# A change to a kernel

A Trainium2 kernel in raw Bass. Each change is traced through the code before it is run; then its result is given, and at the end why.

## The inputs

From the reference program:

~~~python
D_MODEL = 1024
BATCH = 1
SEQ = 1024
DEPTH = 1
D_MIX = D_MODEL
RWKV_HEAD = 64
RWKV_HEADS = 8
RWKV_WIDTH = RWKV_HEADS * RWKV_HEAD
DECAY_LORA = 64
ICLR_LORA = 64
GATE_LORA = 128
MLA_HEADS = 8
MLA_NOPE = 64
MLA_ROPE = 32
MLA_V = 64
MLA_WIDTH = MLA_HEADS * MLA_V
Q_LORA = 384
KV_LORA = 256
ROPE_BASE = 10000.0
ATTN_BLOCK = 128
D_FF = 4 * D_MODEL
ALPHA = (2 * DEPTH) ** 0.25
BETA = (8 * DEPTH) ** -0.25
LN_EPS = 1e-5
RMS_EPS = 1e-6
GN_EPS = 64e-5
RWKV_SPLITS = [RWKV_WIDTH, RWKV_WIDTH, RWKV_WIDTH, DECAY_LORA, ICLR_LORA, GATE_LORA]
MLA_SPLITS = [Q_LORA, KV_LORA, MLA_ROPE]
RWKV_COLS = sum(RWKV_SPLITS)
MLA_COLS = sum(MLA_SPLITS)
IN_COLS = RWKV_COLS + MLA_COLS
kernel_name = "hymba_rwkv7_mla_deepnorm_layer"
_drawn_inputs = setup_inputs
def setup_inputs(seed: int = 0) -> dict:
    key = jax.random.key(seed)
    ks = jax.random.split(key, 26)
    f32 = jnp.float32
    nrm = lambda k, shape, s: jax.random.normal(k, shape, f32) * s
    L = DEPTH
    x = jax.random.normal(ks[0], (BATCH, SEQ, D_MODEL), f32)
    offset = jax.random.randint(ks[1], (BATCH, 1), 0, 4096, dtype=jnp.int32)
    positions = (offset + jnp.arange(SEQ, dtype=jnp.int32)[None, :]).astype(jnp.int32)
    return {
        "x": x,
        "positions": positions,
        "w_in": nrm(ks[2], (L, D_MODEL, IN_COLS), D_MODEL ** -0.5),
        "shift_mu": jax.random.uniform(ks[3], (L, RWKV_COLS), f32),
        "decay_w0": jax.random.uniform(ks[4], (L, RWKV_WIDTH), f32, -5.0, 1.0),
        "decay_w2": nrm(ks[5], (L, DECAY_LORA, RWKV_WIDTH), 0.1),
        "iclr_a0": nrm(ks[6], (L, RWKV_WIDTH), 0.5),
        "iclr_a2": nrm(ks[7], (L, ICLR_LORA, RWKV_WIDTH), 0.1),
        "gate_g2": nrm(ks[8], (L, GATE_LORA, RWKV_WIDTH), GATE_LORA ** -0.5),
        "k_k": 0.85 + nrm(ks[9], (L, RWKV_WIDTH), 0.05),
        "k_a": 1.0 + nrm(ks[10], (L, RWKV_WIDTH), 0.05),
        "r_k": nrm(ks[11], (L, RWKV_HEADS, RWKV_HEAD), 0.1),
        "lnx_g": 1.0 + nrm(ks[12], (L, RWKV_WIDTH), 0.1),
        "lnx_b": nrm(ks[13], (L, RWKV_WIDTH), 0.01),
        "q_norm_g": 1.0 + nrm(ks[14], (L, Q_LORA), 0.1),
        "w_uq": nrm(ks[15], (L, Q_LORA, MLA_HEADS * (MLA_NOPE + MLA_ROPE)), Q_LORA ** -0.5),
        "kv_norm_g": 1.0 + nrm(ks[16], (L, KV_LORA), 0.1),
        "w_ukv": nrm(ks[17], (L, KV_LORA, MLA_HEADS * (MLA_NOPE + MLA_V)), KV_LORA ** -0.5),
        "w_out": nrm(ks[18], (L, D_MIX, D_MODEL), BETA * D_MIX ** -0.5),
        "ln1_g": 1.0 + nrm(ks[19], (L, D_MODEL), 0.1),
        "ln1_b": nrm(ks[20], (L, D_MODEL), 0.01),
        "w_ffn1": nrm(ks[21], (L, D_MODEL, D_FF), D_MODEL ** -0.5),
        "w_ffn2": nrm(ks[22], (L, D_FF, D_MODEL), BETA * D_FF ** -0.5),
        "ln2_g": 1.0 + nrm(ks[23], (L, D_MODEL), 0.1),
        "ln2_b": nrm(ks[24], (L, D_MODEL), 0.01),
    }
def setup_inputs(seed=0):
    import zlib
    import numpy as np
    out = dict(_drawn_inputs(seed))
    spreads = {}
    factors = {'decay_w2': 5.632,
     'k_k': 61.592,
     'k_a': 17.667,
     'lnx_g': 8.275,
     'lnx_b': 64.0,
     'q_norm_g': 8.0,
     'kv_norm_g': 7.917,
     'ln1_b': 5.671,
     'ln2_b': 5.711}
    for name, (base, spread) in spreads.items():
        noise = np.random.default_rng([zlib.crc32(name.encode()), seed]).standard_normal(out[name].shape)
        drawn = base * np.exp(spread * noise) if base else spread * noise
        out[name] = __import__('jax').numpy.asarray(drawn.astype(out[name].dtype))
    for name, factor in factors.items():
        out[name] = (out[name] * factor).astype(out[name].dtype)
    return out
~~~

## The kernel

This version passes the check below. Parts that the changes do not touch are left out, as marked.

~~~python
from contextlib import ExitStack
import numpy as np
import concourse.bass as bass
from concourse import mybir
ALU = mybir.AluOpType
ACT = mybir.ActivationFunctionType
F32 = mybir.dt.float32
F32R = mybir.dt.float32r
I32 = mybir.dt.int32
AX_X = mybir.AxisListType.X
P = 128
D = 1024
S = 1024
KT = D // P
TT = S // P
HALF = 512
NH = 8
HD = 64
ROPE = 32
RW = NH * HD
RT = RW // P
# ... lines 22 to 27 left out
LN_EPS, RMS_EPS, GN_EPS = 1e-5, 1e-6, 64e-5
CH = 64
NC_ = S // CH
# ... lines 31 to 36 stand in the diff
C_KK = C_A0 + RT
C_KA = C_KK + RT
C_RK = C_KA + RT
# ... lines 40 to 50 left out
class Steps:
    def __init__(self, sem):
        self.sem, self.base, self.n = sem, 0, 0
    def on(self, eng):
        self.eng, self.base, self.n = eng, self.base + self.n, 0
        return self
    def mark(self, ins):
        ins.then_inc(self.sem, 1)
        self.n += 1
        return self.n
    def wait(self, n=None):
        self.eng.wait_ge(self.sem, self.base + (self.n if n is None else n))
    def enter(self, trip, per):
        self.start, self.per = self.base + self.n, per
        self.base, self.n = self.start + trip * per, 0
    def leave(self, trips):
        assert self.n == self.per, f"the body marks {self.n} steps"
        self.base, self.n = self.start + trips * self.per, 0
# ... lines 69 to 71 left out
    def at(self, name, kb, shape, dtype=F32):
        return self.nc.alloc_sbuf_tensor_at(name, shape, dtype, offset=BASE + int(kb * KB))
def sems(nc, ctx, *names):
    return [ctx.enter_context(nc.semaphore(n)) for n in names]
def project3(nc, outs, w_hi, w_lo, r_hi, r_lo, tiles):
    for kt in range(tiles):
# ... lines 78 to 82 left out
def split2(nc, dve, raw, hi, lo, hi_sem, count, lo_sem):
    nc.vector.tensor_copy(hi, raw).then_inc(hi_sem, 1)
    dve.wait_ge(hi_sem, count)
    nc.vector.tensor_tensor(lo, raw, hi.bitcast(F32), ALU.subtract).then_inc(lo_sem, 1)
# ... lines 87 to 96 left out
        last = nc.tensor.matmul(out[:, c, tt, :], square[:, tt * P:(tt + 1) * P], ones_block[:, 0:P:HD],
                                start=True, stop=True)
# ... lines 99 to 113 left out
def input_projection(nc, mem, k, t, x, w_in, positions):
# ... lines 115 to 120 left out
    hT, cols, ident, ps = k.hT, k.cols, k.ident, k.ps
# ... lines 122 to 148 left out
    kk = mem.at("kk_tile", 30, [P, NC_, CH])
# ... lines 150 to 159 left out
    Z, A_, W, X = 4, 6, 6, 4
    SUM_BANK = (0, 0, 2, 2)
    pe32, sw32, rot64 = slice(64, 96), slice(96, 128), slice(64, 128)
    own = (slice(0, 64), slice(64, P))
# ... lines 164 to 169 left out
    flat = lambda b: ps[:, b:b + 2, :].rearrange("p b n -> p (b n)")
# ... lines 171 to 176 left out
    with ExitStack() as ctx:
# ... lines 178 to 204 left out
        def _(sp):
            sp.dma_start(ident[:], k.d_ident).then_inc(consts_in, 16)
# ... lines 207 to 214 left out
            sp.dma_start(pos[:], positions.to_broadcast([P, S])).then_inc(pos_in, 16)
# ... lines 216 to 241 left out
            for n in range(TRIPS):
# ... lines 243 to 249 left out
                if 0 < c <= RT:
                    sp.wait_ge(keys_decayed, c)
                    sp.dma_start(k.kk_d[:, c - 1, :], all_of(kk)).then_inc(kk_out, 16)
# ... lines 253 to 259 left out
                if n == FIRST_C:
                    sp.wait_ge(rotated, 1)
                    for j in range(4):
                        for i, part in enumerate((pe32, sw32)):
                            sp.dma_start(k.trig_d[i, 32 * j:32 * j + 32, :], trig[part, :]).then_inc(trig_out, 16)
# ... lines 265 to 289 left out
        def _(pe):
            mm = nc.tensor.matmul
# ... lines 292 to 399 left out
        def _(act):
# ... lines 401 to 427 left out
            def rates(c):
# ... lines 429 to 440 left out
                A(all_of(beta[c % 2]), flat(A_), ACT.Sigmoid, bias=cols[:, C_A0 + c:C_A0 + c + 1]).then_inc(rate_done, 1)
# ... lines 442 to 469 left out
            for n, (_, _, _, width) in enumerate(LATENTS):
                act.wait_ge(sum_mm, n + 1)
                act.wait_ge(init, 2)
                A(root[n][:], flat(4 + 2 * n), ACT.Sqrt, scale=1.0 / width, bias=rms_eps[:]).then_inc(rooted, 1)
# ... lines 474 to 515 left out
        def _(dve):
# ... lines 517 to 524 left out
            def mix(j, n):
# ... lines 526 to 528 left out
                V.scalar_tensor_tensor(dst, flat(2 * j)[:, 0:S - 1], cols[:, C_MU + slab:C_MU + slab + 1], dst,
                                       ALU.mult, ALU.add).then_inc(h_mixed[j], 1)
            def angles_a():
# ... lines 532 to 535 left out
                step.wait()
                step.mark(V.tensor_scalar(a, a, col(C_FREQ), None, ALU.mult))
                step.wait()
                step.mark(V.tensor_scalar(u, a, 1.0 / PI2, MAGIC, ALU.mult, ALU.add))
                step.wait()
                step.mark(V.tensor_scalar(u, u, MAGIC, None, ALU.subtract))
                step.wait()
                step.mark(V.scalar_tensor_tensor(a, u, -C1, a, ALU.mult, ALU.add))
            def angles_b():
                a, u = trig[rot64, :], turns[rot64, :]
                for c in (C2, C3):
                    step.wait()
                    step.mark(V.scalar_tensor_tensor(a, u, -c, a, ALU.mult, ALU.add))
                step.wait()
                step.mark(V.tensor_scalar(a, a, PI_BELOW, -PI_BELOW, ALU.min, ALU.max))
                step.wait()
                step.mark(V.scalar_tensor_tensor(turns[pe32, :], trig[pe32, :], -1.0, trig[pe32, :], ALU.mult, ALU.max))
                step.wait()
                V.tensor_scalar(trig[pe32, :], turns[pe32, :], -1.0, float(np.pi / 2), ALU.mult, ALU.add)\
                    .then_inc(sin_in, 1)
            def add_squares():
                for j in range(2):
                    dve.wait_ge(h_mixed[j], 3)
                for n, (_, tiles, _, _) in enumerate(LATENTS):
                    dve.wait_ge(squared, n + 1)
                    for c in range(1, tiles):
                        if c > 1:
                            step.wait()
# ... lines 564 to 567 left out
            def rotate_key():
                dve.wait_ge(sin_out, 1)
                step.mark(V.tensor_scalar(trig[rot64, :], trig[rot64, :], cols[rot64, C_SIGN:C_SIGN + 1], None, ALU.mult))
                step.wait()
                step.mark(V.tensor_tensor(key_rot[pe32, :], hT[pe32, T_PE, :], trig[pe32, :], ALU.mult))
                step.mark(V.tensor_tensor(turns[pe32, :], hT[sw32, T_PE, :], trig[sw32, :], ALU.mult))
                step.wait()
                V.tensor_tensor(key_rot[pe32, :], key_rot[pe32, :], turns[pe32, :], ALU.add).then_inc(rotated, 1)
            def invert(n):
                dve.wait_ge(rooted, n + 1)
                step.mark(V.reciprocal(root[n][:], root[n][:]))
            def normalise(n):
                step.wait()
# ... lines 581 to 590 left out
            def key_norm(c):
                dve.wait_ge(keys_rooted, c + 1)
                step.mark(V.tensor_scalar(norm[:, c, :, :], norm[:, c, :, :], 1e-12, None, ALU.max))
                step.wait()
                V.reciprocal(norm[:, c, :, :], norm[:, c, :, :]).then_inc(norm_done, 1)
            def decay_sum(c):
# ... lines 597 to 602 left out
                step.wait()
                step.mark(V.memset(chunked(reset[:])[:, :, 0:1], 0.0))
                step.wait()
                V.tensor_tensor_scan(all_of(cum), reset[:], all_of(logw), 0.0, ALU.mult, ALU.add).then_inc(cum_done, 1)
            def keys(c):
# ... lines 608 to 619 left out
            def decay_keys(c):
                dve.wait_ge(decayed, 2 * c + 1)
                dve.wait_ge(beta_done, c + 1)
                V.tensor_tensor(kk[:, :, 1:CH], kk[:, :, 1:CH], decay[:, :, 0:CH - 1], ALU.mult).then_inc(keys_decayed, 1)
            def mask_low(c):
# ... lines 625 to 630 left out
                V.tensor_tensor(low[:], chunked(flat(X)), strict, ALU.mult).then_inc(low_ready, 1)
            def later_rests():
                for n, (raw, hi, lo) in enumerate((k.w_rot, k.w_key)):
                    dve.wait_ge(up_hi, n + 1)
                    V.tensor_tensor(lo[:], raw[:], hi[:].bitcast(F32), ALU.subtract).then_inc(up_lo, 1)
            def value_rest():
                dve.wait_ge(val_hi, 1)
                raw, hi, lo = k.w_val
# ... lines 639 to 648 left out
            V.tensor_scalar(keep[:], cols[:, C_MU:C_MU + SLABS], -1.0, 1.0, ALU.mult, ALU.add).then_inc(keep_done, 1)
# ... lines 650 to 672 left out
        def _(pool):
            G = nc.gpsimd
            def widen(c):
# ... lines 676 to 678 left out
                G.tensor_copy(out, src).then_inc(wide_done, 1)
            def blend(c):
                pool.wait_ge(key_rate, c + 1)
                pool.wait_ge(kk_done, c + 1)
                G.tensor_tensor(hT[:, T_K + c, :], hT[:, T_K + c, :], rate[:], ALU.mult).then_inc(blend_done, 1)
            def undecay_beta(c):
                pool.wait_ge(decayed, 2 * c + 2)
                pool.wait_ge(beta_done, c + 1)
                G.tensor_tensor(beta[c % 2][:], beta[c % 2][:], undecay[:], ALU.mult).then_inc(beta_ready, 1)
# ... lines 688 to 691 left out
def mla(nc, mem, k, t):
    input_projection(nc, mem, k, t, *k.layer_in)
    hT, ident, ones, ps = k.hT, k.ident, k.ones, k.ps
    ym_hi, ym_lo = k.ym_hi, k.ym_lo
    lat_hi, lat_lo = k.lat_hi, k.lat_lo
    SETS = 3
    v_all = mem.at("v_all", 118, [P, TT, NH // 2, 3, HD])
    q_hi = [mem.at(f"q_hi{z}", 142 + 16 * z, [P, S], F32R) for z in range(SETS)]
    q_lo = [mem.at(f"q_lo{z}", 146 + 16 * z, [P, S], F32R) for z in range(SETS)]
    k_hi = [mem.at(f"k_hi{z}", 150 + 16 * z, [P, S], F32R) for z in range(SETS)]
    k_lo = [mem.at(f"k_lo{z}", 154 + 16 * z, [P, S], F32R) for z in range(SETS)]
    probs = [mem.at(f"probs{n}", 70 + 4 * n, [P, S]) for n in range(3)]
    w_nope = (k.w_nope_raw, mem.at("w_nope_hi", 197, [P, QLT, NH, HD], F32R),
              mem.at("w_nope_lo", 106, [P, QLT, NH, HD], F32R))
    w_val = k.w_val
# ... lines 707 to 713 stand in the diff
    k.first_decay, k.first_undecay, k.first_kd, k.first_rd = (
        mem.at(n, 86 + j, [P, RT, CH]) for j, n in enumerate(("decay_0", "undecay_0", "k_undecayed_0", "r_decayed_0")))
# ... lines 716 to 718 left out
    blocks = lambda x, c: x.rearrange("(c n e) -> c n e", c=NB, n=P)[c][:, 0:SB * CH]\
        .rearrange("n (i j) -> n i j", j=CH)[:, :, 0:SB]
# ... lines 721 to 723 left out
    stage_hi = [mem.at(f"stage_hi{j}", 54 + 8 * j, [P, S], F32R) for j in range(2)]
    stage_lo = [mem.at(f"stage_lo{j}", 58 + 8 * j, [P, S], F32R) for j in range(2)]
    k.att_v, k.att_sum = mem.at("att_v", 203, [P, HALF]), mem.at("att_sum", 205, [P, HALF])
# ... lines 727 to 738 stand in the diff
                             for n, rows in (("nope", HD), ("rope", ROPE), ("kn", HD)))
    clear_parts = [rows[a:min(a + P, rows.shape[0]), :]
                   for rows in (x.rearrange("(a d) -> a d", d=HALF) for x in (k.inv_d, k.inv_t_d))
                   for a in range(0, rows.shape[0], P)]
    A, O = (0, 1), (6, 7)
    T = ((2, 3), (4, 5))
    PAIRS = ((4, 5), (6, 7), (2, 3))
    flat = lambda pair, rows=slice(0, P): ps[rows, pair[0]:pair[0] + 2, :].rearrange("p b n -> p (b n)")
# ... lines 747 to 750 left out
    S_ORDER = list(range(TT - 1, -1, -1))
    LATE = {1: ("nope", 2), 2: ("key", 2), 3: ("nope", 3), 4: ("key", 3)}
    TURNS = {0: (7, 6), 1: (5, 4), 2: (3, 2), 3: (1, 0), 4: (None, "m")}
# ... lines 754 to 759 stand in the diff
             ("nope", 1), ("key", 1))
    EARLY = 2
    PLACE = {name: (n % 3, n // 3) for n, name in enumerate(FRONT)}
    made_by = lambda name: PLACE[name][1] + (PLACE[name][0] >= EARLY)
    STAGED = (("key", 0), ("nope", 0), ("rope", 0), ("nope", 1), ("key", 1), LATE[1], LATE[2], ("rope", 1), LATE[3], LATE[4])
# ... lines 765 to 792 left out
        names = [name for name, _ in TAKES]
        return sum(b in banks for _, banks in TAKES[:names.index(what)])
# ... lines 795 to 802 stand in the diff
        late_made, rot_out, turn_in, turned, rot_sum, staged_hi, staged_lo, values_taken = sems(
            nc, ctx, "b_late_made", "b_rot_out", "b_turn_in", "b_turned", "b_rot_sum", "b_staged_hi", "b_staged_lo",
            "b_values_taken")
        stage_out = sems(nc, ctx, "b_stage_out0", "b_stage_out1")
# ... lines 807 to 812 stand in the diff
        st_ready, exp_done, pv_done, o_read, y_ready, y_split, y_moved = sems(
            nc, ctx, "b_st_ready", "b_exp_done", "b_pv_done", "b_o_read", "b_y_ready", "b_y_split", "b_y_moved")
        block = ctx.enter_context(nc.Block())
        @block.sync
        def _(sp):
# ... lines 818 to 833 left out
            def load(h):
# ... lines 835 to 837 left out
                sp.wait_ge(st_ready, TT * (h - SETS + 1))
                for n, (q, kk) in enumerate(((q_hi, k_hi), (q_lo, k_lo))):
                    for dst, src in ((q[z][0:HD, :], nope_d[n][HD * h:HD * (h + 1), :]),
                                     (q[z][HD:HD + ROPE, :], rope_d[n][ROPE * h:ROPE * (h + 1), :]),
                                     (kk[z][0:HD, :], key_d[n][HD * h:HD * (h + 1), :])):
                        sp.dma_start(dst.bitcast(F32), src).then_inc(set_in[z], 16)
            turn(0)
            sp.dma_start(causal[:], t["causal"]).then_inc(causal_in, 16)
# ... lines 846 to 850 left out
            turn(1)
            for name in STAGED[3:5]:
# ... lines 853 to 859 stand in the diff
            for h in range(NH - 1):
                if h + 1 in LATE:
                    leaves(LATE[h + 1])
                if h == 1:
                    leaves(("rope", 1))
                if h + SETS < NH:
                    load(h + SETS)
                if h == 4:
                    for j in range(2):
                        sp.wait_ge(stage_out[j], moved(STAGED[len(STAGED) - 2 + j]))
                    sp.wait_ge(late_made, len(LATE))
                    for dst, src in ((hT[:, T_K:T_K + RT, :], k.key_d), (hT[:, T_R:T_R + RT, :], k.r_d),
                                     (k.kk_all[:], k.kk_d)):
# ... lines 873 to 879 stand in the diff
                    sp.wait_ge(solve_done, 1 + NB)
                    for c in range(NB):
                        sp.dma_start(blocks(k.inv_t_d, c), solve[:, c, :, :]).then_inc(x_out, 16)
                        sp.dma_start(blocks(k.inv_d, c), solved[c][:]).then_inc(x_out, 16)
                if h >= 5:
                    sp.wait_ge(st_ready, TT * (h + 1))
                    dst, src = ((k.cum_all, k.cum_d), (k.beta_all, k.beta_d))[h - 5]
                    sp.dma_start(dst[:], src).then_inc(reloaded, 16)
                if h == 6:
                    sp.wait_ge(x_out, 32 * NB)
                    for x, dst in zip((k.inv_t_d, k.inv_d, k.low_d), k.first_tiles):
                        for p in range(2):
                            own = slice(64 * p, 64 * p + 64)
# ... lines 893 to 897 left out
                if h == 2:
                    sp.wait_ge(zeros_out, 16 * len(clear_parts))
                    sp.wait_ge(late_made, len(LATE))
                sp.wait_ge(y_split, 2 * h + 2)
# ... lines 902 to 905 left out
            sp.wait_ge(y_moved, 64 * (NH - 2))
            sp.wait_ge(reloaded, 16 * 5)
            sp.wait_ge(small_in, 16 * 5)
            sp.wait_ge(first_in, 16 * 6)
        @block.tensor
        def _(pe):
            mm = nc.tensor.matmul
# ... lines 913 to 944 left out
            def rows_out(h):
                for b in range(2):
                    pe.wait_ge(a_free[b], FREES[b] * h)
                    pe.wait_ge(row_ready[b], h)
            def late_item(h):
                rows_out(h)
                PRODUCT[LATE[h][0]](LATE[h][1], A).then_inc(late_made, 1)
            def take(h, what, b):
                if FREES[b] * h + nth(what, b) > 0:
                    pe.wait_ge(a_free[b], FREES[b] * h + nth(what, b))
# ... lines 955 to 963 left out
            def s_item(h, qt):
                z = h % SETS
                if qt == S_ORDER[0]:
                    set_ready(h)
                    if h in LATE:
                        pe.wait_ge(staged_lo, STAGE[LATE[h]][1] + 1)
                    elif h:
                        rows_out(h)
                q = q_hi[z][0:96, qt * P:(qt + 1) * P]
# ... lines 973 to 984 stand in the diff
                    if b == 0:
                        pe.wait_ge(m_ready, h + 1)
                    for n in range(4):
                        last = mm(ps[0:1, b, n * P:(n + 1) * P], top_r[:, 4 * b + n:4 * b + n + 1], ident_r[:],
                                  start=True, stop=True)
                    last.then_inc(item[b], 1)
            def st(h, kt):
                g, z, i = kt % 2, h % SETS, TT * h + kt
                if i >= 2:
                    pe.wait_ge(exp_done, i - 1)
# ... lines 995 to 997 left out
                for b in range(2):
                    lo = max(kt * P, b * HALF)
                    if lo >= (b + 1) * HALF:
                        continue
# ... lines 1002 to 1015 stand in the diff
                for b in range(2):
                    lo = max(kt * P, b * HALF)
                    if lo >= (b + 1) * HALF:
                        continue
                    last = mm(ps[:, O[b], lo - b * HALF:HALF], pair[:, 64 * (h % 2):64 * (h % 2) + P],
                              probs[kt % 3][:, lo:(b + 1) * HALF], start=kt == 0, stop=kt == (3, 7)[b])
                last.then_inc(pv_done, 1)
            def sweep(h, more):
                turns = LATE_TURNS if h + 1 in LATE else TURNS
                def turn(what):
                    if what is None or not more:
# ... lines 1027 to 1029 left out
                    elif what == "m":
# ... lines 1031 to 1036 left out
                    if kt >= 1:
                        pv(h, kt - 1)
                    turn(turns.get(kt, (None, None))[1])
# ... lines 1040 to 1046 stand in the diff
                for qt in qts:
                    s_item(0, qt)
                if name:
                    front(name)
            m_item(0)
            pe.wait_ge(ones_set, 1)
            for name in FRONT[-3:]:
                left(name)
            for h in range(NH):
                sweep(h, h < NH - 1)
        @block.scalar
        def _(act):
# ... lines 1059 to 1066 left out
            def stage_product(name):
# ... lines 1068 to 1071 left out
                A_(stage_hi[j][:], flat(PAIRS[pair]), ACT.Copy).then_inc(staged_hi, 1)
            def stage_late(h):
                j = stage_free(LATE[h])
                act.wait_ge(late_made, h)
                A_(stage_hi[j][:], flat(A), ACT.Copy).then_inc(staged_hi, 1)
# ... lines 1077 to 1080 left out
            def rotary_out(i):
# ... lines 1082 to 1087 left out
                A_(rot_raw[:], flat(PAIRS[pair]), ACT.Copy).then_inc(rot_out, 1)
# ... lines 1089 to 1095 left out
            def row(h):
                act.wait_ge(item[0], USES[0] * (h + 1))
                A_(q_hi[h % SETS][ONE, 0:HALF], ps[0:1, A[0], :], ACT.Copy).then_inc(row_ready[0], 1)
            def sweep(h, more):
                late = h + 1 in LATE
                for kt in range(TT):
                    act.wait_ge(st_ready, TT * h + kt + 1)
                    if TT * h + kt >= 3:
                        act.wait_ge(pv_done, TT * h + kt - 2)
                    A_(probs[kt % 3][:, kt * P:S], flat(T[kt % 2])[:, kt * P:S], ACT.Exp, scale=SCALE)\
                        .then_inc(exp_done, 1)
                    if late and kt == 0:
                        stage_late(h + 1)
                    if h == 1 and kt == 2:
                        stage_rope(1)
                    if more and kt == (6 if late else 5):
                        row(h + 1)
                    if not more and kt == 5:
                        act.wait_ge(reloaded, 16 * 5)
                        act.wait_ge(x_out, 32 * NB)
                        A_(k.first_decay[:], k.cum_all[:, :, 0:CH], ACT.Exp, scale=-EXP_M05)
                        A_(k.first_undecay[:], k.cum_all[:, :, 0:CH], ACT.Exp, scale=EXP_M05).then_inc(first_exps, 1)
# ... lines 1118 to 1131 left out
            for i, table in enumerate((cos4, sin4)):
                act.dma_start(table[:], k.trig_d[i]).then_inc(turns_in, 16)
# ... lines 1134 to 1148 left out
        def _(dve):
            step = k.dve_steps.on(dve)
            V = nc.vector
            def rotate(i):
                dve.wait_ge(turns_in, 32)
# ... lines 1154 to 1158 left out
                V.tensor_tensor(rope_a[:], rope_a[:], rope_b[:], ALU.add).then_inc(rot_sum, 1)
            def rest(name, banks=None):
                j, n = STAGE[name]
                dve.wait_ge(staged_hi, n + 1)
                src = rope_a[:] if name[0] == "rope" else flat(banks or PAIRS[PLACE[name][0]])
                V.tensor_tensor(stage_lo[j][:], src, stage_hi[j][:].bitcast(F32), ALU.subtract).then_inc(staged_lo, 1)
            def maxima(h, qts):
                for qt in qts:
# ... lines 1167 to 1173 stand in the diff
                step.mark(V.tensor_tensor(top[:], tops[:, 0, :], tops[:, 1, :], ALU.max))
                step.wait()
                V.tensor_scalar(top_r[:], top[:], -1.0, None, ALU.mult).then_inc(m_ready, 1)
                if between:
                    rest(between)
                dve.wait_ge(item[1], USES[1] * (h + 1))
                V.tensor_copy(q_hi[h % SETS][ONE, HALF:S], ps[0:1, A[1], :]).then_inc(row_ready[1], 1)
            def invert(h, n):
                cut = slice(P * n, P * (n + 1))
                dve.wait_ge(o_read, h + 1)
                V.reciprocal(k.att_sum[:, cut], k.att_sum[:, cut]).then_inc(inverted, 1)
            for z in range(SETS):
                step.mark(V.tensor_copy(k_hi[z][pe32, :], k.key_rot[pe32, :]))
            dve.wait_ge(nope_hi, 1)
            V.tensor_tensor(w_nope[2][:], w_nope[0][:], w_nope[1][:].bitcast(F32), ALU.subtract).then_inc(nope_split, 1)
            rest(("key", 0))
            step.wait()
            for z in range(SETS):
                last = V.tensor_tensor(k_lo[z][pe32, :], k.key_rot[pe32, :], k_hi[z][pe32, :].bitcast(F32), ALU.subtract)
            last.then_inc(key_ready, 1)
# ... lines 1194 to 1237 stand in the diff
        @block.gpsimd
        def _(pool):
            G = nc.gpsimd
            def head_leaves(h):
                pool.wait_ge(inverted, 4 * (h + 1))
                if h:
                    pool.wait_ge(y_moved, 64 * h)
                G.tensor_tensor(k.att_out[:], k.att_v[:], k.att_sum[:], ALU.mult).then_inc(y_ready, 1)
                pool.wait_ge(y_ready, h + 1)
                G.tensor_tensor(k.att_hi[:], k.att_out[:], ones[:, 0:1].to_broadcast([P, HALF]), ALU.mult)\
                    .then_inc(y_split, 1)
# ... lines 1249 to 1255 stand in the diff
                last = G.memset(q_lo[z][ONE, :].bitcast(F32), 0.0)
            last.then_inc(consts_set, 1)
            pool.wait_ge(consts_set, 1)
            G.memset(v_all[:, :, :, 1, :].rearrange("p t i d -> p (t i) d"), 1.0).then_inc(ones_set, 1)
            pool.wait_ge(turns_in, 32)
# ... lines 1261 to 1263 left out
            G.tensor_tensor(rope_a[:], rot_raw[:], cos4[:], ALU.mult).then_inc(turned, 1)
            pool.wait_ge(turn_in, P * 2)
            G.tensor_tensor(rope_b[:], rope_b[:], sin4[:], ALU.mult).then_inc(turned, 1)
            pool.wait_ge(turned, 4)
            G.tensor_tensor(rope_a[:], rope_a[:], rope_b[:], ALU.add).then_inc(rot_sum, 1)
            step = k.pool_steps.on(pool)
            def solve_steps(js):
                for j in js:
                    shape = [P, NB, j, SB - 1 - j]
                    part = outer[:, :, 0:j * (SB - 1 - j)].rearrange("p c (a b) -> p c a b", a=j)
                    step.mark(G.tensor_tensor(part, solve[:, :, 0:j, j:j + 1].to_broadcast(shape),
                                              solve[:, :, j:j + 1, j + 1:SB].to_broadcast(shape), ALU.mult))
                    step.wait()
                    rest = solve[:, :, 0:j, j + 1:SB]
                    step.mark(G.tensor_tensor(rest, rest, part, ALU.add))
                    step.wait()
            for h in range(NH - 2):
                head_leaves(h)
                if h == 0:
                    pool.wait_ge(solve_in, 16 * NB)
# ... lines 1284 to 1286 left out
                if h == 4:
# ... lines 1288 to 1290 left out
                    pool.wait_ge(late_made, len(LATE))
                    for c in range(NB):
                        G.tensor_copy(solved[c][:], solve[:, c, :, :].rearrange("p a b -> p b a")).then_inc(solve_done, 1)
# ... lines 1294 to 1298 left out
        at = tt % 4 * P
        last = nc.tensor.matmul(outs[tt // 4][:, at:at + P], wide[:, tt * P:(tt + 1) * P], ident[:], start=True, stop=True)
    return last
SB = 32
NB = RT * 16 // SB
# ... lines 1304 to 1306 left out
    k.later, k.w_out = t["gate_g2"], t["w_out"]
def rwkv_chunks(nc, mem, k):
    ident, ps = k.ident, k.ps
    hT, cum, kk_all, beta, mask, merge = k.hT, k.cum_all, k.kk_all, k.beta_all, k.mask, k.own_merge
    at = [118.0]
    def new(name, shape, dtype=F32, copies=1):
# ... lines 1313 to 1329 left out
    bk_tok = new("bk_tok", [P, 2, RT, CH], copies=2)
# ... lines 1331 to 1334 left out
    rhs = new("rhs", tile)
    state_sum = new("state_sum", tile)
# ... lines 1337 to 1343 stand in the diff
    Y0 = RT
    cols = lambda c: slice(c * CH, (c + 1) * CH)
    view = lambda bank, n=RT, at=0: ps[:, bank, at * CH:(at + n) * CH].rearrange("p (c n) -> p c n", n=CH)
    now = lambda m: slice(m * CH, (m + 1) * CH)
    with ExitStack() as ctx:
# ... lines 1349 to 1360 left out
        def _(sp):
            def values(n):
                part = slice(n * S // 4, (n + 1) * S // 4)
                sp.dma_start(hT[:, T_V:T_V + RT, part], k.v_d[:, :, part]).then_inc(v_in[n], 16)
            values(0)
            for m in range(1, NC_):
                if m >= 3:
                    sp.wait_ge(sa_mm, m - 2)
                if m == 3:
                    for n in range(1, 4):
                        values(n)
                    sp.dma_start(k.gate[:], k.later).then_inc(gate_in, 16)
# ... lines 1373 to 1382 left out
        def _(pe):
            mm = nc.tensor.matmul
# ... lines 1385 to 1505 left out
        def _(act):
# ... lines 1507 to 1533 left out
            A(k.att_sum[own[0], :], ps[own[0], B_BKT, :], ACT.Copy).then_inc(sums_left, 1)
            A(k.att_v[own[0], :], ps[own[1], B_BKT, :], ACT.Copy).then_inc(values_left, 1)
# ... lines 1536 to 1549 left out
        def _(dve):
# ... lines 1551 to 1563 left out
            def state_out(n):
                dve.wait_ge(s_mm, n + 1)
                step.mark(V.tensor_tensor(state_sum[:], state[n % 2][:], view(B_SA), ALU.add))
                step.wait()
                if n >= 1:
                    dve.wait_ge(y_mm, n)
                V.tensor_tensor(state[1 - n % 2][:], state_sum[:],
# ... lines 1571 to 1577 stand in the diff
                dve.wait_ge(scores_mm, m + 1)
                if m >= 2:
                    dve.wait_ge(y_mm, m - 1)
                both = mask[:].rearrange("p (o n) -> p o n", o=1).to_broadcast([P, RT, P])
                until = mask[:, CH:P].rearrange("p (o n) -> p o n", o=1).to_broadcast([P, RT, CH])
# ... lines 1583 to 1585 left out
            def invert_sums(n):
                part = slice(P * n, P * (n + 1))
# ... lines 1588 to 1590 left out
            def last_head_split(n):
                rows, tile = slice(HD, P), RT - 1
                if n == 0:
                    step.wait()
                    step.mark(V.tensor_tensor(k.att_out[:], k.att_v[:], k.att_sum[:], ALU.mult))
                elif n == 1:
                    step.wait()
                    step.mark(V.tensor_copy(k.att_hi[:], k.att_out[:]))
                    step.wait()
                else:
                    src, part = slice(64 * (n - 2), 64 * (n - 1)), slice((n - 2) * HALF, (n - 1) * HALF)
# ... lines 1602 to 1604 left out
            V.tensor_copy(k.att_sum[own[1], :], ps[own[0], B_V, :]).then_inc(sums_left, 1)
            V.tensor_copy(k.att_v[own[1], :], ps[own[1], B_V, :]).then_inc(values_left, 1)
            V.tensor_scalar(centre[:], k.eye[:], -1.0 / HD, None, ALU.add).then_inc(centred, 1)
# ... lines 1608 to 1626 left out
        def _(pool):
            G = nc.gpsimd
# ... lines 1629 to 1635 left out
def layer_norm_stats(nc, dve, step, rows, stats, mean_var):
    a = step.mark(nc.vector.bn_stats(stats[:, 0, :], rows[:, 0:HALF]))
    step.mark(nc.vector.bn_stats(stats[:, 1, :], rows[:, HALF:D]))
    step.wait()
# ... lines 1640 to 1644 left out
def mix_ffn(nc, mem, k, t, out):
    ps, x1, ident = k.ps, k.x1, k.ident
# ... lines 1647 to 1649 left out
    LO, HI = slice(0, HALF), slice(HALF, S)
# ... lines 1651 to 1701 left out
    def pieces(tag, *spec):
        made, where = [], {}
        for i, (names, raw, hi, lo) in enumerate(spec):
            shape = [P, len(names), HALF]
# ... lines 1706 to 1777 left out
    with ExitStack() as ctx:
# ... lines 1779 to 1808 left out
        def _(sp):
# ... lines 1810 to 1819 left out
            sp.dma_start(gain1[:], t["ln"][0:1, :].to_broadcast([P, D])).then_inc(rows_in, 16)
            sp.dma_start(bias1[:], t["ln"][1:2, :].to_broadcast([P, D])).then_inc(rows_in, 16)
# ... lines 1822 to 1921 left out
        def _(pe):
# ... lines 1923 to 2091 left out
            for u in range(PLAIN, NU):
                for name in ORDER:
# ... lines 2094 to 2098 left out
                    elif n >= 8:
                        before, j = divmod(n - 8, 7)
# ... lines 2101 to 2303 left out
        def _(dve):
# ... lines 2305 to 2307 left out
            def w_low(u, i):
                raw, hi, lo = wset(u)[0][i]
# ... lines 2310 to 2324 left out
            def invert(h):
                dve.wait_ge(gn_root, h + 1)
                V.reciprocal(scale[:, :, 4 * h:4 * h + 4, :], scale[:, :, 4 * h:4 * h + 4, :]).then_inc(gn_scaled, 1)
# ... lines 2328 to 2425 left out
            def low_t(n, kt):
                src = {1: b12_raw[:, kt, :], 2: xt_raw[:, kt, :], 3: t3_raw[:, kt, :], 4: xt_raw[:, HK + kt, :]}[n]
                hi, lo = (x_hi[:, kt, HI], x_lo[:, kt, HI]) if n == 1 else (t_hi[n][:, kt, :], t_lo[n][:, kt, :])
# ... lines 2429 to 2530 left out
            def base(n):
                dve.wait_ge(read2, 4)
                for h in range(2):
                    if n < 2:
                        at, part = xo[:, 4 + 2 * h:6 + 2 * h, (HI, LO)[n]], u3_all[h][:]
                    else:
                        at, part = xo[:, 2 * h:2 * h + 2, LO], p1_all[:, 2 * h:2 * h + 2, :]
# ... lines 2538 to 2580 left out
        def _(pool):
            G = nc.gpsimd
# ... lines 2583 to 2654 left out
            def add(i):
# ... lines 2656 to 2671 left out
    mem = Memory(nc)
# ... lines 2673 to 2675 left out
    k.ident = mem.at("ident", 0, [P, P])
# ... lines 2677 to 2683 left out
    k.kk = mem.at("kk", 191, [P, RT, S])
# ... lines 2685 to 2691 left out
    k.merge = mem.at("merge", 153, [P, 12, P], I32)
# ... lines 2693 to 2708 left out
        k.ps = ctx.enter_context(nc.psum_tensor("banks", [P, 8, HALF], F32))
# ... lines 2710 to 2717 left out
def lay_out(i):
# ... lines 2719 to 2722 left out
    last = np.concatenate([np.zeros((D, HD), np.float32), pe, pe[:, swap]], axis=1)
# ... lines 2724 to 2741 left out
    merge = [(same & (rc // b % 2 == 1) & (cc // b == rc // b - 1)) for b in (1, 2, 4, 8, 16, 32)]
    merge = np.stack([m for mm in merge for m in (mm, mm.T)], axis=1).astype(np.int32)
# ... lines 2744 to 2767 left out
~~~

## The check

Each version is built for the chip and then run in the instruction-level simulator with its race detector on. The run must end, and the outputs must be finite and agree with the reference within bounds. A version can fail by a data race, a semaphore race, a deadlock, NaN or inf, wrong values, a read of memory that it has not written, or a refusal by the build. The simulator fills memory that was never written with NaN and refuses most reads of bytes that still belong to an earlier tile.

## Change 1, to the kernel above

~~~diff
--- before.py
+++ after.py
@@ -31,6 +31,7 @@
 EXP_M05 = float(np.exp(-0.5))
 SCALE = float((HD + ROPE) ** -0.5)
 NEG = -1.0e30
+TALLEST = 3.0e38
 C_MU = 0
 C_W0 = C_MU + SLABS
 C_A0 = C_W0 + RT
@@ -707,7 +708,7 @@
     solve = mem.at("solve", 82, [P, NB, SB, SB])
     solved = [mem.at(f"solved{c}", kb, [P, SB, SB]) for c, kb in enumerate((18, 34))]
     outer = mem.at("outer", 30, [P, NB, 256])
-    k.own_merge = mem.at("own_merge", 111, [P, 12, CH], I32)
+    k.own_merge = mem.at("own_merge", 111, [P, 1, CH], I32)
     k.eye = mem.at("eye", 114, [P, CH])
     k.mask = mem.at("mask", 114.25, [P, P])
     k.first_tiles = [mem.at(n, 115 + j, [P, RT, CH]) for j, n in enumerate(("inverse_t_0", "inverse_0", "low_t_0"))]
@@ -727,12 +728,13 @@
     k.att_out = mem.at("att_out", 191, [P, HALF])
     k.att_hi, k.att_lo = mem.at("att_hi", 193, [P, HALF], F32R), mem.at("att_lo", 195, [P, HALF], F32R)
     causal = mem.at("causal", 1.5, [P, P])
-    causal_r = mem.at("causal_r", 2, [P, P], F32R)
+    ceiling = mem.at("ceiling", 2, [P, P])
+    later = mem.at("later_keys", 112, [P, HALF])
     ident_r = mem.at("ident_r", 2.5, [P, P], F32R)
     top = mem.at("row_max", 3, [P, TT])
     tops = mem.at("row_max_parts", 3.25, [P, 2, TT])
     top_r = mem.at("neg_row_max_r", 3.125, [P, TT], F32R)
-    zeros = mem.at("zeros", 112, [P, HALF])
+    zeros = mem.at("zeros", 190, [P, HALF // 2])
     own_hi = mem.at("own_hi", 197, [P, HALF], F32R)
     dram = lambda name, shape: nc.dram_tensor(name, shape, F32, kind="Internal").ap()
     nope_d, rope_d, key_d = ([dram(f"{n}_d{j}", [NH * rows, S]) for j in range(2)]
@@ -754,6 +756,8 @@
     LATE_TURNS = {0: ("late", None), 1: (None, 7), 2: (6, 5), 3: (4, 3), 4: (2, 1), 5: (0, None), 6: (None, "m")}
     TAKES = [(qt, (0, 1) if qt >= TT // 2 else ((TT - 1 - qt) % 2,)) for qt in S_ORDER] + [("m", (0, 1))]
     BANKS = dict(TAKES)
+    BESIDE = ((7, 6), (5, 4), (3, 2), (1, 0), (None, None), (None, None), (None, None), (None, None))
+    BESIDE_LATE = ((None, None), (None, 7), (6, 5), (4, 3), (2, 1), (0, None), (None, None), (None, None))
     USES = [sum(b in banks for _, banks in TAKES) for b in range(2)]
     FREES = [n - 1 for n in USES]
     FRONT = (("rot", 0), ("key", 0), ("value", 0), ("value", 1), ("nope", 0), ("value", 2), ("rot", 1), ("value", 3),
@@ -795,8 +799,8 @@
     with ExitStack() as ctx:
         solve_in, solve_done, x_out, small_in, first_in = sems(
             nc, ctx, "b_solve_in", "b_solve_done", "b_x_out", "b_small_in", "b_first_in")
-        causal_in, key_ready, causal_rr, ones_set, consts_set, zeroed, zeros_out, turns_in, reloaded = sems(
-            nc, ctx, "b_causal_in", "b_key_ready", "b_causal_r", "b_ones_set", "b_consts_set", "b_zeroed",
+        causal_in, key_ready, ident_rr, ones_set, consts_set, zeroed, zeros_out, turns_in, reloaded = sems(
+            nc, ctx, "b_causal_in", "b_key_ready", "b_ident_r", "b_ones_set", "b_consts_set", "b_zeroed",
             "b_zeros_out", "b_turns_in", "b_reloaded")
         nope_hi, nope_split = sems(nc, ctx, "b_nope_hi", "b_nope_split")
         made = sems(nc, ctx, "b_made0", "b_made1", "b_made2")
@@ -807,6 +811,7 @@
         set_in = sems(nc, ctx, "b_set_in0", "b_set_in1", "b_set_in2")
         m_ready, inverted, first_exps, head0_in = sems(
             nc, ctx, "b_m_ready", "b_inverted", "b_first_exps", "b_head0_in")
+        later_set, ceiling_set, bounded = sems(nc, ctx, "b_later_set", "b_ceiling_set", "b_bounded")
         item = sems(nc, ctx, "b_item0", "b_item1")
         a_free = sems(nc, ctx, "b_a_free0", "b_a_free1")
         row_ready = sems(nc, ctx, "b_row_ready0", "b_row_ready1")
@@ -853,7 +858,9 @@
                 leaves(name)
             sp.wait_ge(zeroed, 1)
             for part in clear_parts:
-                sp.dma_start(part, zeros[0:part.shape[0], :]).then_inc(zeros_out, 16)
+                n = part.shape[0]
+                sp.dma_start(part.rearrange("n (a d) -> n a d", a=2),
+                             zeros[0:n, :].rearrange("n (o d) -> n o d", o=1).to_broadcast([n, 2, HALF // 2])).then_inc(zeros_out, 16)
             sp.wait_ge(values_taken, RT)
             for c in range(NB):
                 sp.dma_start(solve[:, c, :, :], blocks(k.low_d, c)).then_inc(solve_in, 16)
@@ -873,7 +880,7 @@
                         sp.dma_start(dst, src).then_inc(reloaded, 16)
                     for p in range(2):
                         own = slice(64 * p, 64 * p + 64)
-                        sp.dma_start(k.own_merge[own, :, :], t["merge"][own, :, own]).then_inc(small_in, 16)
+                        sp.dma_start(k.own_merge[own, :, :], t["merge"][own, 11:12, own]).then_inc(small_in, 16)
                         sp.dma_start(k.eye[own, :], t["ident"][own, own]).then_inc(small_in, 16)
                     sp.dma_start(k.mask[:], t["chunk_mask"]).then_inc(small_in, 16)
                 if h == 5:
@@ -973,12 +980,7 @@
                 for n, b in enumerate(BANKS[qt]):
                     take(h, qt, b)
                     keys = slice(n * HALF, min((n + 1) * HALF, (qt + 1) * P))
-                    diag = keys.stop == (qt + 1) * P
-                    width = keys.stop - keys.start
-                    last = mm(ps[:, b, 0:width], q, k_hi[z][0:96, keys], start=True, stop=not diag)
-                    if diag:
-                        last = mm(ps[:, b, width - P:width], causal_r[:], ident_r[:], start=False, stop=True)
-                    last.then_inc(item[b], 1)
+                    mm(ps[:, b, 0:keys.stop - keys.start], q, k_hi[z][0:96, keys], start=True, stop=True).then_inc(item[b], 1)
             def m_item(h):
                 for b in range(2):
                     take(h, "m", b)
@@ -1002,14 +1004,11 @@
                     out = ps[:, T[g][b], lo - b * HALF:HALF]
                     q = slice(lo, (b + 1) * HALF)
                     keys = slice(kt * P, (kt + 1) * P)
-                    diag = lo == kt * P
                     for n, (kk, qq) in enumerate(((k_hi, q_hi), (k_hi, q_lo), (k_lo, q_hi))):
-                        last = mm(out, kk[z][0:97, keys], qq[z][0:97, q], start=n == 0, stop=n == 2 and not diag)
-                    if diag:
-                        last = mm(out[:, 0:P], ident_r[:], causal_r[:], start=False, stop=True)
+                        last = mm(out, kk[z][0:97, keys], qq[z][0:97, q], start=n == 0, stop=n == 2)
                 last.then_inc(st_ready, 1)
             def pv(h, kt):
-                pe.wait_ge(exp_done, TT * h + kt + 1)
+                pe.wait_ge(bounded, TT * h + kt + 1)
                 if kt == 0 and h:
                     pe.wait_ge(o_read, h)
                 pair = v_all[:, kt, h // 2, :, :].rearrange("p a d -> p (a d)")
@@ -1040,7 +1039,7 @@
                 pv(h, TT - 1)
             for name in FRONT[EARLY:8]:
                 front(name)
-            pe.wait_ge(causal_rr, 2)
+            pe.wait_ge(ident_rr, 1)
             pe.wait_ge(key_ready, 1)
             pe.wait_ge(consts_set, 1)
             for qts, name in (((7, 6), FRONT[8]), ((5, 4), FRONT[9]), ((3, 2, 1, 0), None)):
@@ -1167,7 +1166,16 @@
                     for n, b in enumerate(BANKS[qt]):
                         dve.wait_ge(item[b], USES[b] * h + nth(qt, b) + 1)
                         width = min(HALF, (qt + 1) * P - n * HALF)
-                        V.reduce_max(tops[:, n, qt:qt + 1], ps[:, b, 0:width], AX_X).then_inc(a_free[b], 1)
+                        scores, peak = ps[:, b, 0:width], tops[:, n, qt:qt + 1]
+                        if n * HALF + width == (qt + 1) * P:
+                            V.tensor_tensor_reduce(scores, scores, later[:, HALF - width:HALF], 1.0, NEG, ALU.add, ALU.max, peak)\
+                                .then_inc(a_free[b], 1)
+                        else:
+                            V.reduce_max(peak, scores, AX_X).then_inc(a_free[b], 1)
+            def bound(h, kt):
+                dve.wait_ge(exp_done, TT * h + kt + 1)
+                own = probs[kt % 3][:, kt * P:(kt + 1) * P]
+                V.tensor_tensor(own, own, ceiling[:], ALU.min).then_inc(bounded, 1)
             def max_row(h, between=None):
                 for b in range(2):
                     dve.wait_ge(a_free[b], FREES[b] * (h + 1))
@@ -1194,44 +1202,61 @@
             rotate(0)
             rest(("nope", 0))
             rest(("rope", 0))
+            V.tensor_copy(ident_r[:], ident[:]).then_inc(ident_rr, 1)
             dve.wait_ge(causal_in, 16)
-            V.tensor_copy(causal_r[:], causal[:]).then_inc(causal_rr, 1)
-            V.tensor_copy(ident_r[:], ident[:]).then_inc(causal_rr, 1)
+            V.tensor_scalar(ceiling[:], causal[:], 0.0, TALLEST, ALU.is_equal, ALU.mult).then_inc(ceiling_set, 1)
             step.mark(V.memset(tops[:], NEG))
             step.wait()
+            dve.wait_ge(later_set, 2)
             maxima(0, (7, 6))
             maxima(0, (5, 4))
             rest(("nope", 1))
             maxima(0, (3, 2))
             maxima(0, (1, 0))
             max_row(0, ("key", 1))
+            dve.wait_ge(ceiling_set, 1)
             for h in range(NH - 1):
-                if h + 1 in LATE:
-                    rest(LATE[h + 1], A)
-                for qts, n in (((7, 6), 0), ((5,), 1), ((4,), 2), ((3, 2), 3), ((1, 0), None)):
-                    maxima(h + 1, qts)
-                    if h == 1 and n == 1:
+                late = h + 1 in LATE
+                for kt, qts in enumerate(BESIDE_LATE if late else BESIDE):
+                    before, after = qts
+                    if before is not None and not late:
+                        maxima(h + 1, (before,))
+                    bound(h, kt)
+                    if late and kt == 0:
+                        rest(LATE[h + 1], A)
+                    if late and before is not None:
+                        maxima(h + 1, (before,))
+                    if h == 1 and kt == 3:
                         rest(("rope", 1))
-                    if h and n is not None:
-                        invert(h - 1, n)
-                max_row(h + 1)
-            for n in range(4):
-                invert(NH - 2, n)
-            def own_leaves():
+                    if after is not None:
+                        maxima(h + 1, (after,))
+                    if h and kt < 4:
+                        invert(h - 1, kt)
+                    if kt == (6 if late else 4):
+                        max_row(h + 1)
+            def own_leaves(n):
                 rows, tile = lo64, RT - 1
-                dve.wait_ge(inverted, 4 * (NH - 1))
-                dve.wait_ge(y_split, 2 * (NH - 2))
-                step.mark(V.tensor_tensor(k.att_out[:], k.att_v[:], k.att_sum[:], ALU.mult))
-                dve.wait_ge(zeros_out, 16 * len(clear_parts))
-                dve.wait_ge(x_out, 32 * NB)
-                step.wait()
-                step.mark(V.tensor_copy(own_hi[:], k.att_out[:]))
-                step.wait()
-                for b in range(2):
+                if n == 0:
+                    dve.wait_ge(inverted, 4 * (NH - 1))
+                    dve.wait_ge(y_split, 2 * (NH - 2))
+                    step.mark(V.tensor_tensor(k.att_out[:], k.att_v[:], k.att_sum[:], ALU.mult))
+                elif n == 1:
+                    dve.wait_ge(zeros_out, 16 * len(clear_parts))
+                    dve.wait_ge(x_out, 32 * NB)
+                    step.wait()
+                    step.mark(V.tensor_copy(own_hi[:], k.att_out[:]))
+                    step.wait()
+                else:
+                    b = n - 2
                     src = slice(64 * b, 64 * b + 64)
                     V.tensor_copy(ym_hi[rows, tile, halves[b]], k.att_out[src, :])
                     V.tensor_tensor(ym_lo[rows, tile, halves[b]], k.att_out[src, :], own_hi[src, :].bitcast(F32), ALU.subtract)
-            own_leaves()
+            for kt in range(TT):
+                bound(NH - 1, kt)
+                if kt < 4:
+                    invert(NH - 2, kt)
+                else:
+                    own_leaves(kt - 4)
             dve.wait_ge(first_exps, 1)
             V.tensor_tensor(k.first_rd[:], hT[:, T_R:T_R + RT, 0:CH], k.first_decay[:], ALU.mult)
             V.tensor_tensor(k.first_kd[:], hT[:, T_K:T_K + RT, 0:CH], k.first_undecay[:], ALU.mult)
@@ -1249,7 +1274,11 @@
                 pool.wait_ge(y_split, 2 * h + 1)
                 G.tensor_tensor(k.att_lo[:], k.att_out[:], k.att_hi[:].bitcast(F32), ALU.subtract).then_inc(y_split, 1)
             G.memset(zeros[:], 0.0).then_inc(zeroed, 1)
-            pool.wait_ge(zeroed, 1)
+            G.memset(later[:], 0.0).then_inc(later_set, 1)
+            pool.wait_ge(later_set, 1)
+            G.affine_select(later[:, HALF - P:HALF], later[:, HALF - P:HALF], [[-1, P]], ALU.is_ge, NEG, base=0,
+                            channel_multiplier=1).then_inc(later_set, 1)
+            pool.wait_ge(later_set, 2)
             for z in range(SETS):
                 G.memset(k_hi[z][ONE, :].bitcast(F32), 1.0)
                 G.memset(k_lo[z][ONE, :].bitcast(F32), 0.0)
@@ -1337,7 +1366,6 @@
     assert at[0] <= 174, at
     k.y_all = y_all = mem.at("y_all", 94, [P, RT, S])
     centre = mem.at("centre", 114.75, [P, CH])
-    LEVEL = 5
     own = (slice(0, 64), slice(64, P))
     B, K, A_, R = 0, 1, 0, 1
     B_SA, B_RY, B_T1, B_X, B_KS, B_B, B_BKT, B_V = range(8)
@@ -1571,7 +1599,7 @@
                                 decay[n % 3][:, :, CH - 1:CH].to_broadcast([P, RT, CH]), ALU.mult)\
                     .then_inc(state_ready, 1)
             def merged(x):
-                m01 = merge[:, 2 * LEVEL + 1:2 * LEVEL + 2, :].to_broadcast([P, RT, CH])
+                m01 = merge[:].to_broadcast([P, RT, CH])
                 return V.copy_predicated(x[:], m01, view(B_X))
             def mask_step(m):
                 q = m % 2
~~~

### Trace

1. Hunks in order.
 - `TALLEST = 3.0e38` is added.
 - `own_merge` at 111 shrinks from 12 slices to 1.
 - `causal_r` becomes `ceiling` at 2 KiB. `later` (2 KiB) is new at 112. `zeros` moves to 190 and halves to 1 KiB.
 - Tables `BESIDE` and `BESIDE_LATE` are added.
 - `causal_rr` becomes `ident_rr`. Semaphores `later_set`, `ceiling_set`, `bounded` are added.
 - The clearing DMA reads `zeros` twice through a broadcast. The merge DMA takes slice 11:12.
 - PE: the causal matmuls leave `s_item` and `st`. `pv` waits on `bounded`, and PE's start waits on `ident_rr`.
 - DVE: `tensor_tensor_reduce` in place on banks 0/1, new `bound` on `probs`, and a reordered head loop with `own_leaves` split in four.
 - Pool: `later` is built. In `rwkv_chunks`, `LEVEL` goes.

2. Space.
 - `later` covers 112 to 114. `w_nope_lo` is 3·8·64·4 = 6144 B, 106 to 112. `own_merge` is 64·4 = 256 B, 111 to 111.25, and `eye` starts at 114. The old `own_merge` (3072 B, to 114) would have overwritten `later` at h = 4; the new one does not.
 - `zeros` is 256·4 = 1024 B, 190 to 191. The last `k_lo` ends at 154+32+4 = 190 and `att_out` starts at 191.
 - `ceiling` is 512 B, 2 to 2.5, before `ident_r`.
 - No printed tile overlaps; some placements are left out.

3. Clearing DMA. `part` is [n,512], viewed as [n,2,256]. The source is [n,1,256] broadcast to [n,2,256]. Element counts agree, and a DMA source may repeat. `sp.wait_ge(zeroed, 1)` still guards it.

4. Merge. The old slice was `2 * LEVEL + 1` = 11. The DMA now brings 11:12, and `merge[:].to_broadcast([P, RT, CH])` reads [P,1,CH]. Same bytes.

5. Mask in `later`. Pool sets 0, waits `later_set` 1, then keeps 0 where p − j ≥ 0 and fills NEG elsewhere in columns 384..511. Scores have query on partitions and key on columns, so j > p is a later key. For qt = 7, bank 1: width 512, 512+512 = 1024, `later[:,0:512]`, with the diagonal in the last 128. Bank 0: 512 ≠ 1024, plain maximum. qt = 4, bank 1: width 128, `later[:,384:512]`. qt = 3: width 512. qt = 0: width 128. All match the removed diagonal matmul. DVE waits `later_set` 2 before its first use.

6. Is the in-place PSUM write legal? `scores` is float32, the only PSUM tensor input is `scores`, and `later` is in SBUF. The Trainium skill's PSUM page allows 4-byte VectorE writes and one PSUM tensor input. PE's next write waits in `take` on `a_free[b]`, raised by this instruction, and the next score matmul has `start=True`. Each bank still gets one `item` and one `a_free` per score use, so `USES` and `FREES` hold. `max_row` waits on both `a_free` before reading `tops`, which covers `peak`.

7. Orientation of `ceiling`. The old `st` added identity.T @ causal, so `causal` is [key, query], the layout of `probs`. `is_equal` 0 times 3e38 gives 3e38 where allowed and 0 where hidden. This needs exact zeros for allowed entries; the table's construction is left out. `dve.wait_ge(ceiling_set, 1)` precedes the first `bound`.

8. Probability ordering. ACT writes `probs[kt%3]` and raises `exp_done`. DVE waits TT·h+kt+1, rewrites 128 columns and raises `bounded`. PE waits the same count. ACT's reuse waits `pv_done` TT·h+kt−2: for i = 3 that is 1, the product of the same slot. Columns outside the diagonal are ordered through DVE's wait on `exp_done`.

9. Does the DVE order deadlock in an ordinary sweep (h = 4..6)? At kt 0 DVE does 7, bound 0, 6. The turn table shows pairs around `pv(kt-1)`. At kt 1, s5 needs row 6 freed, which needs exp 0 only. `pv(h,0)` needs `bounded` 8h+1, already given. At kt 3, DVE does 1, bound 3, 0. At kt 4, DVE does bound 4, then `max_row`. PE's m follows pv 3, which needs bound 3. Exp 4 needs `pv_done` 8h+2. ACT's `row` follows exp 5, which needs pv 2. No cycle on these edges.

10. Late sweep (h = 0..3). DVE: bound 0, then `rest(LATE[h+1], A)`. ACT stages after exp 0 and PE makes the product at kt 0. At kt 2, bound 2 comes before rows 6 and 5. PE's s6 needs only row 7 freed, pv 1 needs bound 1, and s5 needs row 6. Exp 3 needs pv 0. At kt 6, bound 6 precedes `max_row`, and m follows pv 5. For h = 1, ACT stages rope 1 after exp 2 and DVE takes it at kt 3, behind LATE 2, as `STAGED` orders. Closed.

11. Inverts. `invert(h-1, kt)` needs `o_read` h, hence pv(h−1,7), hence bound(h−1,7), which ends DVE's previous sweep. The line raising `o_read` is left out; placed before or just after exp(h,0), it makes no cycle.

12. Last sweep. `own_leaves(0)` follows bound(7,4), with 28 inverts done at kt 0..3. `y_split` 12 comes from pool head 5, whose inverts (24) are in sweep 6. At n = 1 the waits on `zeros_out` and `x_out` hold up bound(7,6), but those DMAs are issued around h = 5 and depend on the pool's solve, not on this sweep. The step wait covers `att_out`, and the next covers `own_hi`.

13. `ident_r`. PE waits `ident_rr` 1; its remaining printed use is `m_item`. The copy no longer needs `causal_in`, since it reads `ident`.

14. What does Exp see now? Hidden scores are no longer lowered. `q_norm_g` is scaled by 8 and `kv_norm_g` by 7.917, so a 64-term product has spread near 8·8·8 = 512, times 0.102 about 52. In row 0 the best of 127 later keys exceeds key 0 by well over 88.7 at times, so Exp overflows to +inf in the diagonal block. Does it spread? `ALU.min` with ceiling 0 gives 0 for +inf, with no multiplication that could make NaN. Allowed entries are at most about 1. `pv` reads only after `bounded`, so no inf reaches a matmul, provided the inf itself is tolerated in `probs`. The stated requirement is on outputs; whether the simulator stops at an intermediate inf is not shown.

15. Weighing. Masks, counts, waits and space close. The only real exposure is the transient inf, which is certain to arise but removed by `V.tensor_tensor(own, own, ceiling[:], ALU.min)` and held from PE by `pe.wait_ge(bounded, TT * h + kt + 1)`. That is also the riskiest new access. The forecast is a pass, with E as the main alternative.

Verdict before the run: it passes the check (chance of passing: 64 in 100).

### Result

The version produced NaN or inf.

~~~text
NonfiniteError: dt.float32@banks_set+1024:[[4096, 128], [1, 1024]]_acted has 24 nonfinite elements, 0.018310546875%
~~~

## Trying a fix

Step 14 found it: `banks_set+1024` with [1, 1024] is banks 2 and 3, so `_acted` is Exp's output for a full-width `kt` 0 block. The 24 infinities are refused before `ALU.min` runs. Hidden scores must be lowered before Exp, off the TensorEngine.

~~~diff
--- before.py
+++ after.py
@@ -32,5 +32,4 @@
 SCALE = float((HD + ROPE) ** -0.5)
 NEG = -1.0e30
-TALLEST = 3.0e38
 C_MU = 0
 C_W0 = C_MU + SLABS
@@ -1009,5 +1008,5 @@
                 last.then_inc(st_ready, 1)
             def pv(h, kt):
-                pe.wait_ge(bounded, TT * h + kt + 1)
+                pe.wait_ge(exp_done, TT * h + kt + 1)
                 if kt == 0 and h:
                     pe.wait_ge(o_read, h)
@@ -1099,5 +1098,5 @@
                 late = h + 1 in LATE
                 for kt in range(TT):
-                    act.wait_ge(st_ready, TT * h + kt + 1)
+                    act.wait_ge(bounded, TT * h + kt + 1)
                     if TT * h + kt >= 3:
                         act.wait_ge(pv_done, TT * h + kt - 2)
@@ -1174,7 +1173,7 @@
                             V.reduce_max(peak, scores, AX_X).then_inc(a_free[b], 1)
             def bound(h, kt):
-                dve.wait_ge(exp_done, TT * h + kt + 1)
-                own = probs[kt % 3][:, kt * P:(kt + 1) * P]
-                V.tensor_tensor(own, own, ceiling[:], ALU.min).then_inc(bounded, 1)
+                dve.wait_ge(st_ready, TT * h + kt + 1)
+                own = flat(T[kt % 2])[:, kt * P:(kt + 1) * P]
+                V.tensor_tensor(own, own, ceiling[:], ALU.add).then_inc(bounded, 1)
             def max_row(h, between=None):
                 for b in range(2):
@@ -1205,5 +1204,5 @@
             V.tensor_copy(ident_r[:], ident[:]).then_inc(ident_rr, 1)
             dve.wait_ge(causal_in, 16)
-            V.tensor_scalar(ceiling[:], causal[:], 0.0, TALLEST, ALU.is_equal, ALU.mult).then_inc(ceiling_set, 1)
+            V.tensor_copy(ceiling[:], causal[:]).then_inc(ceiling_set, 1)
             step.mark(V.memset(tops[:], NEG))
             step.wait()
@@ -1231,6 +1230,6 @@
                     if after is not None:
                         maxima(h + 1, (after,))
-                    if h and kt < 4:
-                        invert(h - 1, kt)
+                    if h and 0 < kt < 5:
+                        invert(h - 1, kt - 1)
                     if kt == (6 if late else 4):
                         max_row(h + 1)
@@ -1254,7 +1253,7 @@
             for kt in range(TT):
                 bound(NH - 1, kt)
-                if kt < 4:
-                    invert(NH - 2, kt)
-                else:
+                if 0 < kt < 5:
+                    invert(NH - 2, kt - 1)
+                if kt >= 4:
                     own_leaves(kt - 4)
             dve.wait_ge(first_exps, 1)
~~~

The mask is now added to the diagonal block in PSUM between `st_ready` and Exp, so hidden entries give 0 and nothing overflows. Exp now depends on VectorE's order. `bound` needs only `st`, and the inverts move one step later, so an `o_read` raised after Exp of `kt` 1 makes no cycle. `st` still reuses its banks after `exp_done`. Left-out lines of the sweeps remain the main risk, then a separate second fault. Chance of passing: 80 in 100.

The patched version passed the check.

The pass bears out the cause and cures it: hidden scores are lowered before Exp, and the masks stay off the TensorEngine. The message says nonfinite, not infinite; "24 infinities" is an inference. Each Exp now waits, through `bounded`, for VectorE's mask of its own `kt`. The later inverts guard against a left-out `o_read` line, and no run tested them alone. `ceiling` is now only a copy of `causal`. The patched version was not run on a chip.

## Why change 1 failed

The deciding rule is the checker's, shown by the message: an activation result must be finite, even in scratch. Before the change, the causal matmul in `st` lowered hidden scores ahead of Exp. The subtracted maximum does not bound them, because `maxima` adds `later` and so covers allowed keys only.

On a chip, likely only the checker objects. `pe.wait_ge(bounded, ...)` keeps the value from every matmul until `min` has replaced it by 0; not run there.

The trace in hindsight. Step 14 reached the fault, then let `V.tensor_tensor(own, own, ceiling[:], ALU.min)` close it. It took the finiteness rule as one on outputs, saying "The stated requirement is on outputs", though it left open whether the simulator stops at an intermediate inf. The printed check also lists "NaN or inf" among the failures without confining it to outputs, so a transient inf was not excluded. Step 15 called that inf "certain to arise" and still forecast a pass. By the trace's own findings, failure by NaN or inf should have come first.

Step 8 proved the order Exp, minimum, product. That order protects the product but says nothing of Exp's own result. The recounted numbers hold: 6144 bytes for `w_nope_lo`, 28 inverts, `y_split` 12, and the bank and slot counts. Step 2's "No printed tile overlaps" is false as written: `own_merge` at 111 lies inside `w_nope_lo`, 106 to 112, as it did before the change. That is harmless, because the DMA into `own_merge` comes after `sp.wait_ge(late_made, len(LATE))`. Step 12 is wrong about the DMAs behind `zeros_out`: they are issued before the head loop after `zeroed`, and only those behind `x_out` are issued at `h == 5` and wait for the pool's solve. Neither slip bears on the failure. Step 7's question about exact zeros in `causal` disappears in the patched version, which adds the table instead of testing it.

To carry over. When a causal mask moves from before an Exp to after it, bound Exp's argument, the unmasked score less the subtracted maximum, times the scale, on the test's inputs. If it can exceed about 88.7, this check fails at the activation itself, whatever later clamps the result.
